# A change to a kernel

A Trainium2 kernel in raw Bass. Each change is traced through the code before it is run; then its result is given, and at the end why.

## The inputs

From the reference program:

~~~python
D_MODEL = 1024
BATCH = 1
SEQ = 128
DEPTH = 1
DEC_BATCH = 1
DEC_SEQ = 512
PAST_LEN = 128
GRID_W = 64
N_HEADS = 8
QK_DIM = 64
V_DIM = 2 * QK_DIM
QK_COLS = N_HEADS * 2 * QK_DIM
V_COLS = N_HEADS * V_DIM
AXIS_DIM = QK_DIM // 2
ROPE_BASE = 10000.0
CONV_W = D_MODEL
CONV_K = 3
N_GROUPS = 4
EXPERTS_PER_GROUP = 4
N_EXPERTS = N_GROUPS * EXPERTS_PER_GROUP
TOP_K = 2
D_EXPERT = 512
Q_BLOCK = 128
IN_COLS = 3 * CONV_W + 2 * QK_COLS + V_COLS + 2 * D_MODEL
EPS = 1e-6
kernel_name = "hybrid_diffusion_conv_diffattn_hmoe_step"
_drawn_inputs = setup_inputs
def setup_inputs(seed: int = 0) -> dict:
    key = jax.random.key(seed)
    ks = jax.random.split(key, 32)
    f32 = jnp.float32
    def nrm(k, shape, scale=1.0):
        return jax.random.normal(k, shape, f32) * scale
    d = D_MODEL
    return {
        "x_prompt": nrm(ks[0], (BATCH, SEQ, d)),
        "x_sample": nrm(ks[1], (DEC_BATCH, DEC_SEQ, d)),
        "cache_k": nrm(ks[2], (DEC_BATCH, DEPTH, PAST_LEN, N_HEADS, 2, QK_DIM)),
        "cache_v": nrm(ks[3], (DEC_BATCH, DEPTH, PAST_LEN, N_HEADS, V_DIM)),
        "c": nrm(ks[4], (DEC_BATCH, d)),
        "c_ctx": nrm(ks[5], (d,)),
        "w_ada": nrm(ks[6], (DEPTH, d, 6 * d), d ** -0.5),
        "b_ada": nrm(ks[7], (DEPTH, 6 * d), 0.02),
        "norm1_g": 1.0 + nrm(ks[8], (DEPTH, d), 0.02),
        "w_in": nrm(ks[9], (DEPTH, d, IN_COLS), d ** -0.5),
        "conv_w": nrm(ks[10], (DEPTH, CONV_K, CONV_W), CONV_K ** -0.5),
        "w_conv_out": nrm(ks[11], (DEPTH, CONV_W, d), CONV_W ** -0.5),
        "q_norm_g": 1.0 + nrm(ks[12], (DEPTH, QK_DIM), 0.02),
        "k_norm_g": 1.0 + nrm(ks[13], (DEPTH, QK_DIM), 0.02),
        "lambda_q1": nrm(ks[14], (DEPTH, QK_DIM), 0.1),
        "lambda_k1": nrm(ks[15], (DEPTH, QK_DIM), 0.1),
        "lambda_q2": nrm(ks[16], (DEPTH, QK_DIM), 0.1),
        "lambda_k2": nrm(ks[17], (DEPTH, QK_DIM), 0.1),
        "subln_g": 1.0 + nrm(ks[18], (DEPTH, V_DIM), 0.02),
        "w_attn_out": nrm(ks[19], (DEPTH, V_COLS, d), V_COLS ** -0.5),
        "w_o": nrm(ks[20], (DEPTH, d, d), d ** -0.5),
        "norm2_g": 1.0 + nrm(ks[21], (DEPTH, d), 0.02),
        "w_grp": nrm(ks[22], (DEPTH, d, N_GROUPS), d ** -0.5),
        "b_grp": nrm(ks[23], (DEPTH, N_GROUPS), 0.01),
        "w_exp": nrm(ks[24], (DEPTH, d, N_EXPERTS), d ** -0.5),
        "b_exp": nrm(ks[25], (DEPTH, N_EXPERTS), 0.01),
        "w1": nrm(ks[26], (DEPTH, N_EXPERTS, d, D_EXPERT), d ** -0.5),
        "w3": nrm(ks[27], (DEPTH, N_EXPERTS, d, D_EXPERT), d ** -0.5),
        "w2": nrm(ks[28], (DEPTH, N_EXPERTS, D_EXPERT, d), D_EXPERT ** -0.5),
    }
def setup_inputs(seed=0):
    import zlib
    import numpy as np
    out = dict(_drawn_inputs(seed))
    spreads = {}
    factors = {'q_norm_g': 6.288,
     'k_norm_g': 2.826,
     'lambda_q1': 8.0,
     'lambda_q2': 4.457,
     'lambda_k2': 3.253,
     'subln_g': 13.319,
     'b_grp': 15.51,
     'b_exp': 14.283,
     'cache_k': 8.0,
     'cache_v': 8.0,
     'norm2_g': 3.943}
    for name, (base, spread) in spreads.items():
        noise = np.random.default_rng([zlib.crc32(name.encode()), seed]).standard_normal(out[name].shape)
        drawn = base * np.exp(spread * noise) if base else spread * noise
        out[name] = __import__('jax').numpy.asarray(drawn.astype(out[name].dtype))
    for name, factor in factors.items():
        out[name] = (out[name] * factor).astype(out[name].dtype)
    return out
~~~

## The kernel

This version passes the check below. Parts that the changes do not touch are left out, as marked.

~~~python
import math
from contextlib import ExitStack
import numpy as np
import concourse.bass as bass
from concourse import mybir
P = 128
D = 1024
N_LAT = 512
N_CTX = 128
T = N_LAT + N_CTX
NT = T // P
CTX = NT - 1
KT = D // P
HEADS = 8
QK = 64
GROUP_HEADS = 4
GROUPS = HEADS // GROUP_HEADS
GW = GROUP_HEADS * P
KEYS = T
KCOLS = KEYS + N_CTX
EXPERTS = 16
EGROUPS = 4
PER_GROUP = EXPERTS // EGROUPS
FF = 512
SLOTS = 128
SLOT_BITS = 7
CHUNKS = T // SLOTS
CH = 4096
PAIR_ROWS = 1024
PAIRS_ALL = 2 * PAIR_ROWS
W_SLOTS = 4
EPS = 1e-6
LAM_INIT = 0.8 - 0.6 * math.exp(0.0)
SM_SCALE = 1.0 / math.sqrt(QK)
BIG = 1e30
COL = {}
for _name, _n in (("b_ada", 48), ("g1", 8), ("g2", 8), ("conv", 24), ("subln", 1), ("cT", 16), ("tokid", NT)):
    COL[_name] = (sum(n for _, n in COL.values()), _n)
COLS = sum(n for _, n in COL.values())
ROW = {}
for _name, _n in (("qg", 64), ("kg", 64), ("lam", 256), ("b_route", 20), ("desc", 4), ("ebase", 16)):
    ROW[_name] = (sum(n for _, n in ROW.values()), _n)
ROWS = sum(n for _, n in ROW.values())
def weight_chunks():
    names = [("ada", n) for n in range(4)]
    for g in range(GROUPS):
        names += [("in", 6 + g), ("in", 8 + g), ("in", 10 + g)]
        names += [("ada", 4 + 4 * g + n) for n in range(4)]
    for c in range(2):
        names += [("in", 2 + c), ("in", 4 + c), ("in", c)]
    for c in range(2):
        names += [("in", 12 + c), ("conv", c), ("in", 14 + c), ("attn", c)]
    return names + [("o", 0), ("o", 1)]
def psum_jobs():
    def ada(lo):
        made = []
        for n in range(lo, lo + 4):
            made.append(("ada", n, "act"))
            if n > lo:
                made.append(("adaT", n - 1, "dve"))
        return made + [("adaT", lo + 3, "dve")]
# ... lines 62 to 87 left out
    last = NT - 1
    jobs += [("rank", last - 1, "dve"), ("x2T", 2 * last + 1, "act"), ("logitT", last, "act"), ("route", last, "dve"), ("rank", last, "dve")]
    return jobs + [("count", 0, "dve")]
JOBS = psum_jobs()
INDEX = {(kind, n): j for j, (kind, n, _) in enumerate(JOBS)}
EMPTIED = []
# ... lines 94 to 97 left out
CHUNK_LIST = weight_chunks()
CHUNK = {name: n for n, name in enumerate(CHUNK_LIST)}
PAIRS = 4
ORDER = [PER_GROUP * (k % EGROUPS) + k // EGROUPS for k in range(EXPERTS)]
XG = 4
# ... lines 103 to 116 left out
def build(nc, io):
    f32, i32, u32 = mybir.dt.float32, mybir.dt.int32, mybir.dt.uint32
    ALU, ACT, AX = mybir.AluOpType, mybir.ActivationFunctionType, mybir.AxisListType.X
    mult, add, sub = ALU.mult, ALU.add, ALU.subtract
    with ExitStack() as ctx:
        def sb(name, cols, dt=f32, rows=P):
            return ctx.enter_context(nc.sbuf_tensor(name, [rows, cols], dt))
        def sem(name):
            return ctx.enter_context(nc.semaphore(name))
# ... lines 126 to 131 left out
        ident = sb("ident", P)
# ... lines 133 to 144 left out
        sm = sb("softmax_stats", 4 * 8)
# ... lines 146 to 161 left out
        Z = 10240
        def at(off, n, rows_=P):
            return arena[0:rows_, off:off + n]
        hT = at(0, KT * T).rearrange("p (k t) -> p k t", k=KT)
        o_tok = at(5120, NT * D).rearrange("p (i n) -> p i n", i=NT)
# ... lines 167 to 170 left out
        amix = [at(Z + 11264 + 640 * b, 640) for b in range(2)]
        aT = [at(Z + 12544 + 640 * b, 640) for b in range(2)]
# ... lines 173 to 183 left out
        PADW = T + 4
# ... lines 185 to 209 left out
        xgT = at(4096, 1024).rearrange("p (k s) -> p k s", k=KT)
        sg = at(Z, 512)
        hh = at(Z + 512, 512)
        hhT = at(Z + 1024, 512).rearrange("p (k s) -> p k s", k=4)
        acc_lat = [at(Z + 1536 + 1024 * b, 1024) for b in range(2)]
        acc_ctx = [at(Z + 8192 + 1024 * b, 1024) for b in range(2)]
        gated = at(Z + 7168, 1024)
        gate2 = at(Z + 5120, 2048).rearrange("p (v n) -> p v n", v=2)
        slot = [ring[:, CH * s:CH * (s + 1)] for s in range(W_SLOTS)]
        gu_slot = [slot[2], slot[3], slot[0], slot[1]]
        psum = ctx.enter_context(nc.psum_tensor("psum", [P, 4096], f32))
        pair = [psum[:, 1024 * j:1024 * (j + 1)] for j in range(PAIRS)]
        table_psum = pair[PAIRS - 1][:, 512:512 + EXPERTS * CHUNKS]
        weight_psum = pair[PAIRS - 2][:, 512:512 + EXPERTS * CHUNKS]
        def col(name):
            return cols[:, COL[name][0]:COL[name][0] + COL[name][1]]
        def row(name):
            return rows[:, ROW[name][0]:ROW[name][0] + ROW[name][1]]
        rows_dram, h2_dram = io["rows_scratch"], io["h2_scratch"]
        def chunk_src(name):
            kind, n = name
            w = {"ada": io["w_ada"], "in": io["w_in"], "conv": io["w_conv_out"], "attn": io["w_attn_out"], "o": io["w_o"]}[kind]
            return w[:, 512 * n:512 * (n + 1)].rearrange("(k p) n -> p k n", p=P)
        def up_src(w, e):
            return w[e].rearrange("(k p) n -> p k n", p=P)
        def down_src(e):
            return io["w2"][e].rearrange("(k p) n -> p k n", p=P)
        s_cols, s_rows, s_rope, s_rwts = sem("cols_loaded"), sem("rows_loaded"), sem("rope_loaded"), sem("router_loaded")
        s_x = sem("x_loaded")
        s_kc = [sem(f"cached_k_loaded{g}") for g in range(GROUPS)]
        s_vc = [sem(f"cached_v_loaded{g}") for g in range(GROUPS)]
        s_w = [sem(f"weights_loaded{s}") for s in range(W_SLOTS)]
        s_job = sem("psum_job_done")
        s_emptied = {"dve": sem("emptied_by_dve"), "act": sem("emptied_by_act")}
        s_pool, s_dve, s_act = sem("pool_steps"), sem("dve_steps"), sem("act_steps")
        s_const = sem("constants_made")
        s_silu, s_siluc = sem("silu_act"), sem("silu_c_made")
        s_mod1 = sem("mod1_ready")
        s_xss, s_xsd, s_xrs, s_xn = sem("x_squares"), sem("x_sqrt"), sem("x_rstd"), sem("xn_ready")
        s_lamx, s_lame = sem("lam_sums"), sem("lam_exp")
        s_ropek = sem("rope_tables")
        s_sq, s_ss, s_sd, s_zn, s_m1, s_zr = (sem(n) for n in ("qk_squares", "qk_sums", "qk_sqrt", "qk_normed", "qk_cos_part", "qk_roped"))
        s_nk, s_nv = sem("new_k_stored"), sem("new_v_stored")
        s_tail = sem("first_scores_tail")
        s_scores, s_max, s_exp, s_mix = sem("scores"), sem("maxes"), sem("exps"), sem("mixed_probs")
        s_aTp, s_aT, s_pv, s_o = sem("probs_transposed"), sem("probsT_copied"), sem("pv_done"), sem("o_copied")
        s_oss, s_osd, s_on = sem("o_squares"), sem("o_sqrt"), sem("o_normed")
        s_rowpack, s_rowsT, s_rowsout = sem("rowpack_ready"), sem("rowsT_copied"), sem("rows_stored")
        s_g1rows, s_m2rows, s_g2rows = sem("gate1_rows"), sem("mod2_rows"), sem("gate2_rows")
        s_uT, s_ccp = sem("conv_ready"), sem("cc_ready")
        s_gc, s_ga, s_mixT = sem("gate_conv"), sem("gate_attn"), sem("merged")
        s_x2 = sem("x2_ready")
        s_x2ss, s_x2sum, s_x2sd, s_h2, s_h2out = sem("x2_squares"), sem("x2_sums"), sem("x2_sqrt"), sem("h2_ready"), sem("h2_stored")
        s_rpart = sem("router_bias_parts")
        s_rexp_in, s_rexp, s_mask, s_hot = sem("route_exp_in"), sem("route_exp"), sem("masks_ready"), sem("one_hots_ready")
        s_ramp, s_table, s_pairs, s_meta = sem("ramp_made"), sem("table_summed"), sem("slot_pairs_ready"), sem("meta_ready")
        s_slot = sem("slot_tokens_ready")
        s_xg = [sem(f"tokens_gathered{b}") for b in range(XG)]
# ... lines 268 to 279 left out
        def emptied(eng, j):
            who, count = EMPTIED[j]
            eng.wait_ge(s_emptied[who], count)
        def job_done(eng, kind, n):
            eng.wait_ge(s_job, INDEX[(kind, n)] + 1)
        def job_psum(kind, n):
            return pair[INDEX[(kind, n)] % PAIRS]
        def more_chunks(eng, body):
            eng.wait_ge(s_meta, 1)
            total = eng.value_load(meta[0:1, 32:33], min_val=0, max_val=EXPERTS * CHUNKS)
            with eng.If(total > 0):
                with eng.Fori(0, EXPERTS) as e:
                    count = eng.value_load(meta[0:1, bass.ds(e, 1)], min_val=0, max_val=T)
                    base = eng.value_load(meta[0:1, bass.ds(e + 16, 1)], min_val=0, max_val=EXPERTS * CHUNKS)
                    with eng.Fori(1, CHUNKS) as c:
                        with eng.If(count > c * SLOTS):
                            body(e, c, base + c - 1)
        @block.sync
        def _(sp):
            sp.dma_start(cols[:, :], io["cols"]).then_inc(s_cols, 16)
            sp.dma_start(rows[:, :], io["rows"].to_broadcast([P, ROWS])).then_inc(s_rows, 16)
            def load_chunk(n):
                if n >= W_SLOTS:
                    sp.wait_ge(s_job, last_use(CHUNK_LIST[n - W_SLOTS]) + 1)
                sp.dma_start(slot[n % W_SLOTS].rearrange("p (k n) -> p k n", k=KT), chunk_src(CHUNK_LIST[n])).then_inc(s_w[n % W_SLOTS], 16)
# ... lines 305 to 318 left out
            def mod_row(dst, r):
                return sp.dma_start(dst, rows_dram[8 * r:8 * (r + 1), :].rearrange("a b -> (a b)").unsqueeze(0).to_broadcast([P, D]))
# ... lines 321 to 329 left out
            def load_gate_up(e, b):
                for j, w in enumerate((io["w1"], io["w3"])):
                    sp.dma_start(gu_slot[2 * b + j].rearrange("p (k n) -> p k n", k=KT), up_src(w, e)).then_inc(s_wgu[b], 16)
            def load_down(e, b):
                sp.dma_start(down[b].rearrange("p (k n) -> p k n", k=4), down_src(e)).then_inc(s_wd[b], 16)
# ... lines 335 to 342 left out
            sp.wait_ge(s_xg[0], 16)
            sp.dma_start(io["y_prompt"], x_sb[:, D * CTX:D * NT]).then_inc(s_outx, 16)
            load_down(ORDER[0], 0)
            emptied(sp, INDEX[("wo", 2 * NT - 1)])
# ... lines 347 to 357 left out
            def more(e, c, k):
                sp.wait_ge(s_d, k * 2 + 2 * EXPERTS)
                for j, w in enumerate((io["w1"], io["w3"])):
                    sp.dma_start(gu_slot[j].rearrange("p (k n) -> p k n", k=KT), up_src(w, e)).then_inc(s_ofw, 16)
                sp.dma_start(down[0].rearrange("p (k n) -> p k n", k=4), down_src(e)).then_inc(s_ofw, 16)
# ... lines 363 to 367 left out
            with sp.If(job > 0):
                sp.wait_ge(s_ofst, job)
                sp.sem_inc(s_ofst, 1)
            sp.wait_ge(s_nk, 16 * GROUPS)
            sp.wait_ge(s_nv, 16 * GROUPS)
        @block.gpsimd
        def _(pool):
            steps = [0]
            def link(ins):
                steps[0] += 1
                ins.then_inc(s_pool, 1)
                pool.wait_ge(s_pool, steps[0])
# ... lines 380 to 387 left out
            for z in range(2 * NT * GROUPS):
# ... lines 389 to 391 left out
                if zz == 0:
                    if g:
                        emptied(pool, INDEX[("kcT", g - 1)])
                        pool.wait_ge(s_pv, 20 * g)
                    pool.dma_start(kc, io["cache_k"][:, GW * g:GW * (g + 1)]).then_inc(s_kc[g], 16)
                    pool.dma_start(v_sb[:, 4, :], io["cache_v"][:, GW * g:GW * (g + 1)]).then_inc(s_vc[g], 16)
# ... lines 398 to 417 left out
            def gather(b, index, signal):
                nc.gpsimd.indirect_dma_start(xg[b], None, h2_dram, bass.IndirectOffsetOnAxis(ap=index, axis=0)).then_inc(signal, 16)
            def take_rows(b, lat, ctx_, signal):
                nc.gpsimd.indirect_dma_start(acc_lat[b], None, io["y_sample"], bass.IndirectOffsetOnAxis(ap=lat, axis=0),
                                             bounds_check=N_LAT - 1, oob_is_err=False).then_inc(signal, 16)
                nc.gpsimd.indirect_dma_start(acc_ctx[b], None, io["y_prompt"], bass.IndirectOffsetOnAxis(ap=ctx_, axis=0),
                                             bounds_check=N_CTX - 1, oob_is_err=False).then_inc(signal, 16)
            def put_lat(b, lat, signal):
                nc.gpsimd.indirect_dma_start(io["y_sample"], bass.IndirectOffsetOnAxis(ap=lat, axis=0), acc_lat[b], None,
                                             bounds_check=N_LAT - 1, oob_is_err=False).then_inc(signal, 16)
            def put_ctx(b, ctx_, signal):
                nc.gpsimd.indirect_dma_start(io["y_prompt"], bass.IndirectOffsetOnAxis(ap=ctx_, axis=0), acc_ctx[b], None,
                                             bounds_check=N_CTX - 1, oob_is_err=False).then_inc(signal, 16)
            pool.wait_ge(s_slot, 1)
            pool.wait_ge(s_h2out, 16 * NT)
            def column(k):
                return slice(ORDER[k] * CHUNKS, ORDER[k] * CHUNKS + 1)
# ... lines 435 to 473 left out
        def _(act):
            A = nc.scalar.activation
            def evict(kind, n, out, in_, func=ACT.Copy):
                job_done(act, kind, n)
                return A(out, in_, func).then_inc(s_emptied["act"], 1)
            def ada_copy(n):
                if n >= 2:
                    job_done(act, "adaT", n - 2)
                evict("ada", n, ada_rows[n % 2][:, :], job_psum("ada", n)[0:2, 0:512])
# ... lines 483 to 488 left out
            act.wait_ge(s_const, 4)
            A(stat[:, NT:2 * NT], stat[:, 0:NT], ACT.Sqrt, bias=eps[:, :], scale=1.0 / D).then_inc(s_xsd, 1)
            act.wait_ge(s_xrs, 1)
            for i in range(NT):
                A(xn[:, i, :], x_sb[:, D * i:D * (i + 1)], ACT.Copy, scale=stat[:, 2 * NT + i:2 * NT + i + 1]).then_inc(s_xn, 1)
            for n in range(4):
                ada_copy(n)
# ... lines 496 to 504 left out
            def qk_stats(z):
                b = z % 2
                job_done(act, "qk", z)
                if z >= 2:
                    act.wait_ge(s_zr, z - 1)
                A(qk_s[b], job_psum("qk", z)[:, 0:512], ACT.Square).then_inc(s_sq, 1)
                act.wait_ge(s_ss, z + 1)
                A(qkstat[:, 16 * b + 8:16 * b + 16], qkstat[:, 16 * b:16 * b + 8], ACT.Sqrt, bias=eps[:, :], scale=1.0 / QK).then_inc(s_sd, 1)
            def qkT_copy(z):
                g, zz = divmod(z, 2 * NT)
                which, i = divmod(zz, NT)
                src = job_psum("qkT", z)[:, 0:GW].rearrange("p (h t) -> p h t", h=GROUP_HEADS)
                if which == 0:
                    dst = qT[:, :, P * i:P * (i + 1)]
                else:
                    off = P * i if i < CTX else KEYS
                    dst = kT[:, :, off:off + P]
                evict("qkT", z, dst, src)
            for g in range(GROUPS):
# ... lines 524 to 527 left out
                def v_copy(i):
                    if i == CTX and g:
                        act.wait_ge(s_nv, 16 * g)
                    ins = evict("v", NT * g + i, v_sb[:, i if i < CTX else 5, :], job_psum("v", NT * g + i)[:, 0:GW])
                    return ins
                v_copy(0)
                qkT_copy(2 * NT * g + 2 * NT - 1)
                evict("kcT", g, kT[:, :, N_LAT:KEYS], job_psum("kcT", g)[:, 0:GW].rearrange("p (h t) -> p h t", h=GROUP_HEADS))
                for i in range(1, NT):
                    v_copy(i)
                for n in range(4):
                    ada_copy(4 + 4 * g + n)
                emptied(act, INDEX[("v", NT * g + CTX)])
                act.dma_start(io["new_v"][:, GW * g:GW * (g + 1)], v_sb[:, 5, :]).then_inc(s_nv, 16)
                def probs_T(n):
                    i = n % NT
                    act.wait_ge(s_aTp, n + 1)
                    if n - 20 * g >= 2:
                        act.wait_ge(s_pv, n - 1)
                    w = KEYS if i < CTX else N_CTX
                    A(aT[n % 2][:, 0:w], psum[:, 3072:3072 + w], ACT.Copy).then_inc(s_aT, 1)
                items = 20
                for m in range(items + 2):
                    n = items * g + m
                    if m >= 2:
                        probs_T(n - 2)
                    if m < items:
                        i = n % NT
                        w = KEYS if i < CTX else N_CTX
                        act.wait_ge(s_max, n + 1)
                        if n >= 2:
                            act.wait_ge(s_mix, n - 1)
                        S = psum[:, 1536 * (n % 2):1536 * (n % 2 + 1)]
                        st = sm[:, 8 * (n % 4):8 * (n % 4) + 8]
                        for c in range(2):
                            last = A(prob[n % 2][:, c, 0:w], S[:, KEYS * c:KEYS * c + w], ACT.Exp, bias=st[:, c:c + 1],
                                     accum_out=st[:, 4 + c:5 + c])
                        last.then_inc(s_exp, 1)
            evict("rowsT", 0, rowpackT[:, :], job_psum("rowsT", 0)[0:64, 0:P])
            act.wait_ge(s_emptied["act"], EMPTIED[INDEX[("rowsT", 0)]][1])
            act.sem_inc(s_rowsT, 1)
            act.wait_ge(s_oss, 1)
            A(ostat[:, 40:80], ostat[:, 0:40], ACT.Sqrt, bias=eps[:, :], scale=1.0 / P).then_inc(s_osd, 1)
            for n in range(KT):
                if n >= 2:
                    job_done(act, "cb", n - 2)
                    emptied(act, INDEX[("cx", n - 2)])
                evict("cc", n, t_cc[n % 2], job_psum("cc", n)[:, 0:T])
            act.wait_ge(s_rowsout, 16)
            for j in range(2 * NT):
                i, half = divmod(j, 2)
                job_done(act, "oT", j)
                A(oT[:, 4 * half:4 * half + 4, P * i:P * (i + 1)], job_psum("oT", j)[:, 0:512].rearrange("p (h t) -> p h t", h=4),
                  ACT.Copy, scale=rowpack[:, 0:1]).then_inc(s_emptied["act"], 1)
            for n in range(KT):
                if n >= 1:
# ... lines 584 to 588 left out
            for j in range(2 * NT):
                i, half = divmod(j, 2)
                act.wait_ge(s_x2, j + 1)
                A(h2[:, i, 512 * half:512 * (half + 1)], x_sb[:, D * i + 512 * half:D * i + 512 * (half + 1)], ACT.Square,
                  accum_out=stat[:, j:j + 1]).then_inc(s_x2ss, 1)
                evict("x2T", j, x2T[:, i, 4 * half:4 * half + 4, :], job_psum("x2T", j)[:, 0:512].rearrange("p (k t) -> p k t", k=4))
                if half:
                    act.wait_ge(s_x2sum, i + 1)
                    A(stat[:, 3 * NT + i:3 * NT + i + 1], stat[:, 2 * NT + i:2 * NT + i + 1], ACT.Sqrt, bias=eps[:, :],
                      scale=1.0 / D).then_inc(s_x2sd, 1)
                    evict("logitT", i, logitT[i % 2], job_psum("logitT", i)[0:20, 0:P])
            act.wait_ge(s_h2, NT)
            act.dma_start(h2_dram[P * CTX:P * NT, :], h2[:, CTX, :]).then_inc(s_h2out, 16)
            act.wait_ge(s_rexp_in, 1)
            A(g_exp, g_less, ACT.Exp)
            A(e_exp, e_less, ACT.Exp).then_inc(s_rexp, 1)
            def tokens_T(k):
                act.wait_ge(s_T, k + 1)
                A(xgT.rearrange("p k s -> p (k s)"), psum[:, 0:1024], ACT.Copy).then_inc(s_xgT, 1)
            def gate(k):
                act.wait_ge(s_gu, k + 1)
                A(sg, psum[:, 1024:1536], ACT.Silu).then_inc(s_sg, 1)
            def hidden_T(k):
                act.wait_ge(s_HT, k + 1)
                A(hhT.rearrange("p k s -> p (k s)"), psum[:, 2048:2560], ACT.Copy).then_inc(s_hhT, 1)
            tokens_T(0)
            gate(0)
# ... lines 616 to 623 left out
            def more(e, c, k):
                tokens_T(k + EXPERTS)
                gate(k + EXPERTS)
                hidden_T(k + EXPERTS)
            more_chunks(act, more)
        @block.vector
        def _(dve):
            V = nc.vector
            steps = [0]
            def link(ins):
                steps[0] += 1
                ins.then_inc(s_dve, 1)
                dve.wait_ge(s_dve, steps[0])
# ... lines 637 to 639 left out
            def ada_copy(n):
                job_done(dve, "adaT", n)
                V.tensor_tensor(mod[:, 8 * n:8 * n + 8].rearrange("p (n v) -> p n v", v=2),
                                job_psum("adaT", n)[:, 0:8].rearrange("p (n v) -> p n v", v=2),
                                col("b_ada")[:, 4 * n:4 * n + 4].unsqueeze(2).to_broadcast([P, 4, 2]), add).then_inc(s_emptied["dve"], 1)
# ... lines 645 to 662 left out
            C = ropet[:, 0:256].rearrange("p (i d) -> p i d", i=4)
            S = ropet[:, 256:512].rearrange("p (i x a f) -> p i x a f", i=4, x=2, a=2)
# ... lines 665 to 677 left out
            def qk_norm(z):
                g, zz = divmod(z, 2 * NT)
                which, i = divmod(zz, NT)
                b = z % 2
                ss, sd, rs = (qkstat[:, 16 * b:16 * b + 8], qkstat[:, 16 * b + 8:16 * b + 16], qkstat[:, 16 * b:16 * b + 8])
                dve.wait_ge(s_sq, z + 1)
                V.reduce_sum(ss, qk_s[b].rearrange("p (s d) -> p s d", d=QK), axis=AX).then_inc(s_ss, 1)
                dve.wait_ge(s_sd, z + 1)
                link(V.reciprocal(rs, sd))
                if z >= 2:
                    dve.wait_ge(s_zr, z - 1)
                ins = V.tensor_tensor(qk_n[b].rearrange("p (s d) -> p s d", d=QK), job_psum("qk", z)[:, 0:512].rearrange("p (s d) -> p s d", d=QK),
                                      rs.unsqueeze(2).to_broadcast([P, 8, QK]), mult)
                ins.then_inc(s_emptied["dve"], 1)
                emptied(dve, INDEX[("qk", z)])
                if i < CTX:
                    V.tensor_tensor(qk_s[b].rearrange("p (s d) -> p s d", d=QK), qk_n[b].rearrange("p (s d) -> p s d", d=QK),
                                    ropeC[:, 256 * which + 64 * i:256 * which + 64 * (i + 1)].unsqueeze(1).to_broadcast([P, 8, QK]),
                                    mult).then_inc(s_m1, 1)
                dve.sem_inc(s_zn, 1)
            items = 20
            for g in range(GROUPS):
                for zz in range(2 * NT):
                    qk_norm(2 * NT * g + zz)
                for n in range(4):
                    ada_copy(4 + 4 * g + n)
                def o_copy(n):
                    h, i = divmod(n, NT)
                    dve.wait_ge(s_pv, n + 1)
                    V.tensor_scalar(o_tok[:, i, P * h:P * (h + 1)], psum[:, 3840:3968], sm[:, 8 * (n % 4) + 6:8 * (n % 4) + 7], None,
                                    mult).then_inc(s_o, 1)
                def mix(n):
                    i = n % NT
                    w = KEYS if i < CTX else N_CTX
                    st = sm[:, 8 * (n % 4):8 * (n % 4) + 8]
                    dve.wait_ge(s_exp, n + 1)
                    link(V.reciprocal(st[:, 6:8], st[:, 4:6]))
                    link(V.scalar_tensor_tensor(out=st[:, 2:3], in0=st[:, 7:8], scalar=nl, in1=st[:, 4:5], op0=mult, op1=mult))
                    if n - 20 * g >= 2:
                        dve.wait_ge(s_aTp, n - 1)
                    V.scalar_tensor_tensor(out=amix[n % 2][:, 0:w], in0=prob[n % 2][:, 1, 0:w], scalar=st[:, 2:3],
                                           in1=prob[n % 2][:, 0, 0:w], op0=mult, op1=add).then_inc(s_mix, 1)
                for m in range(items + 3):
                    n = items * g + m
                    if m >= 3:
                        o_copy(n - 3)
                    if m < items:
                        i = n % NT
                        w = KEYS if i < CTX else N_CTX
                        base = 1536 * (n % 2)
                        st = sm[:, 8 * (n % 4):8 * (n % 4) + 8]
                        dve.wait_ge(s_scores, n + 1)
                        S2 = psum[:, base:base + 2 * KEYS].rearrange("p (c k) -> p c k", c=2)[:, :, 0:w]
                        V.reduce_max(st[:, 0:2], S2, axis=AX, negate=True).then_inc(s_max, 1)
                    if 1 <= m <= items:
                        mix(n - 1)
            emptied(dve, INDEX[("adaT", 11)])
            m6 = mod[:, :].rearrange("p (s k v) -> p s v k", s=6, v=2)
            rp = rowpack[:, :].rearrange("p (s v k) -> p s v k", s=4, v=2)
            V.tensor_copy(rp[:, 0], m6[:, 2])
            V.scalar_tensor_tensor(out=rp[:, 1], in0=m6[:, 4], scalar=1.0, in1=col("g2").unsqueeze(1).to_broadcast([P, 2, KT]), op0=add, op1=mult)
            V.tensor_copy(rp[:, 2], m6[:, 3])
            V.tensor_copy(rp[:, 3], m6[:, 5]).then_inc(s_rowpack, 1)
            dve.wait_ge(s_rowpack, 1)
            dve.wait_ge(s_rwts, 16)
            rw = rwts[:, :].rearrange("p (k n) -> p k n", k=KT)
            for v in range(2):
                link(V.tensor_tensor(rw_fold[:, v], rw, rp[:, 2, v].unsqueeze(2).to_broadcast([P, KT, 20]), mult))
                link(V.reduce_sum(r_part[:, 20 * v:20 * (v + 1)], rw_fold[:, v].rearrange("p k n -> p n k"), axis=AX))
                link(V.tensor_tensor(rw_fold[:, v], rw, rp[:, 1, v].unsqueeze(2).to_broadcast([P, KT, 20]), mult))
            dve.sem_inc(s_rpart, 1)
            job_done(dve, "rbias", 0)
            V.tensor_tensor(r_bias.rearrange("p (v n) -> p v n", v=2), job_psum("rbias", 0)[:, 0:40].rearrange("p (v n) -> p v n", v=2),
                            row("b_route").unsqueeze(1).to_broadcast([P, 2, 20]), add).then_inc(s_emptied["dve"], 1)
            emptied(dve, INDEX[("v", NT * GROUPS - 1)])
            for i in range(NT):
                for half in range(2):
                    tmp = qk_s[half]
                    o_v = o_tok[:, i, 512 * half:512 * (half + 1)]
                    link(V.tensor_tensor(tmp, o_v, o_v, mult))
                    last = V.reduce_sum(ostat[:, 8 * i + 4 * half:8 * i + 4 * half + 4], tmp.rearrange("p (h n) -> p h n", h=4), axis=AX)
            last.then_inc(s_oss, 1)
            dve.wait_ge(s_osd, 1)
            link(V.reciprocal(ostat[:, 0:40], ostat[:, 40:80]))
            for i in range(NT):
                ov = o_tok[:, i, :].rearrange("p (h n) -> p h n", h=HEADS)
                V.tensor_tensor(ov, ov, ostat[:, 8 * i:8 * i + 8].unsqueeze(2).to_broadcast([P, HEADS, P]), mult).then_inc(s_on, 1)
            job_done(dve, "rowsT", 0)
            link(V.tensor_scalar(rowpack[:, 0:1], col("subln"), 1.0 - LAM_INIT, None, mult))
            def pads():
                for b in range(2):
                    for c in (0, N_LAT + 1, N_LAT + 2, T + 3):
                        last = V.memset(t_m[b][:, c:c + 1], 0.0)
                return last
            dve.wait_ge(s_nk, 16 * GROUPS)
            dve.wait_ge(s_nv, 16 * GROUPS)
            link(pads())
            w = col("conv")
            for n in range(KT):
# ... lines 777 to 780 left out
                V.tensor_tensor(t_m[b][:, 1:N_LAT + 1], ps[:, 0:N_LAT], t_cc[b][:, 0:N_LAT], mult)
                V.tensor_tensor(t_m[b][:, N_LAT + 3:T + 3], ps[:, N_LAT:T], t_cc[b][:, N_LAT:T], mult).then_inc(s_emptied["dve"], 1)
                emptied(dve, INDEX[("cx", n)])
                link(V.tensor_scalar(t_cv[b], t_m[b][:, 1:643], w[:, 8 + n:9 + n], None, mult))
# ... lines 785 to 788 left out
                V.tensor_tensor(uT[:, n, 0:N_LAT], ps[:, 0:N_LAT], t_cv[b][:, 0:N_LAT], mult)
                V.tensor_tensor(uT[:, n, N_LAT:T], ps[:, N_LAT:T], t_cv[b][:, N_LAT + 2:T + 2], mult).then_inc(s_emptied["dve"], 1)
            for n in range(KT):
                emptied(dve, INDEX[("gc", n)])
# ... lines 793 to 806 left out
            def residual(j):
                i, n = divmod(j, 2)
                if j:
                    dve.wait_ge(s_x2, j)
                job_done(dve, "wo", j)
                V.tensor_tensor(t_wo, job_psum("wo", j)[:, 0:512], gate1[:, int(i == CTX), 512 * n:512 * (n + 1)],
                                mult).then_inc(s_emptied["dve"], 1)
                emptied(dve, INDEX[("wo", j)])
                xs = x_sb[:, D * i + 512 * n:D * i + 512 * (n + 1)]
                V.tensor_tensor(xs, xs, t_wo, add).then_inc(s_x2, 1)
            def rstd(i):
                return stat[:, 4 * NT + i:4 * NT + i + 1]
            def x2_rstd(i):
                dve.wait_ge(s_x2ss, 2 * i + 2)
                V.tensor_tensor(stat[:, 2 * NT + i:2 * NT + i + 1], stat[:, 2 * i:2 * i + 1], stat[:, 2 * i + 1:2 * i + 2],
                                add).then_inc(s_x2sum, 1)
                dve.wait_ge(s_x2sd, i + 1)
                link(V.reciprocal(rstd(i), stat[:, 3 * NT + i:3 * NT + i + 1]))
            def h2_scaled(i):
                dve.wait_ge(s_m2rows, 64)
                link(V.scalar_tensor_tensor(out=h2[:, i, :], in0=x_sb[:, D * i:D * (i + 1)], scalar=rstd(i),
                                            in1=mod2[:, 0, int(i == CTX), :], op0=mult, op1=mult))
            def h2_shifted(i):
                V.tensor_tensor(h2[:, i, :], h2[:, i, :], mod2[:, 1, int(i == CTX), :], add).then_inc(s_h2, 1)
            def tile_masks(i):
                return rt[i][:, 0:32].rearrange("p (j e) -> p j e", j=2)
            def tile_both(i):
                return rt[i][:, 32:48]
            def tile_upto(i):
                return rt[i][:, 48:64]
            def tile_ranks(i):
                return rt[i][:, 64:66]
            def tile_places(i):
                return rt[i][:, 66:68]
# ... lines 841 to 911 left out
            dve.wait_ge(s_table, NT)
            V.tensor_scalar(idxp[:, :], table_psum, float(PAIRS_ALL), None, add).then_inc(s_pairs, 1)
            dve.wait_ge(s_pairs, 1)
            V.tensor_scalar(idx[:, :], idxp[:, :], PAIR_ROWS - 1, None, ALU.bitwise_and).then_inc(s_slot, 1)
            job_done(dve, "count", 0)
            V.tensor_copy(counts, job_psum("count", 0)[:, 0:16]).then_inc(s_emptied["dve"], 1)
            link(V.tensor_scalar(idx_lat[:, :], idxp[:, :], PAIRS_ALL + PAIR_ROWS - 1, None, ALU.bitwise_and))
            V.tensor_scalar(idx_ctx[:, :], idx_lat[:, :], N_LAT, None, ALU.bitwise_xor)
            dve.wait_ge(s_slot, 1)
            V.tensor_scalar(is_ctx[:, :], idx[:, :], float(N_LAT), None, ALU.is_ge).then_inc(s_rows_of, 1)
            dve.wait_ge(s_rexp, 1)
            gsum, whole = sums[:, 0:NT], sums[:, NT:2 * NT]
# ... lines 924 to 954 left out
            def hidden(k, weight):
                dve.wait_ge(s_sg, k + 1)
                V.scalar_tensor_tensor(out=hh, in0=psum[:, 1536:2048], scalar=weight, in1=sg,
                                       op0=mult, op1=mult).then_inc(s_hh, 1)
            def slot_gates(flag):
                V.scalar_tensor_tensor(out=gated, in0=gate2[:, 1, :], scalar=flag, in1=gate2[:, 0, :], op0=mult,
                                       op1=add).then_inc(s_gate, 1)
            def add_rows(k, b, landed=None):
                dve.wait_ge(s_gate, k + 1)
                for half in range(2):
                    dve.wait_ge(s_d, k * 2 + (half + 1))
                    part = gated[:, 512 * half:512 * (half + 1)]
                    V.tensor_tensor(part, psum[:, 2560 + 512 * half:3072 + 512 * half], part, mult).then_inc(s_prod, 1)
                    dve.wait_ge(s_prod, k * 2 + (half + 1))
                    if landed is not None:
# ... lines 970 to 982 left out
            def more(e, c, k):
                hidden(k + EXPERTS, w_now)
                dve.wait_ge(s_y, k + EXPERTS)
                slot_gates(ctx_now[:, 0:1])
                add_rows(k + EXPERTS, 0)
            more_chunks(dve, more)
        @block.tensor
        def _(pe):
            mm, tr = nc.tensor.matmul, nc.tensor.transpose
            def open_job(kind, n):
                j = INDEX[(kind, n)]
                if j >= PAIRS:
                    emptied(pe, j - PAIRS)
                return pair[j % PAIRS]
            def chunk(name):
                n = CHUNK[name]
                pe.wait_ge(s_w[n % W_SLOTS], 16 * (n // W_SLOTS + 1))
                return slot[n % W_SLOTS].rearrange("p (k n) -> p k n", k=KT)
# ... lines 1001 to 1003 left out
            def ada(n):
                ps = open_job("ada", n)
                w = chunk(("ada", n))
                for k in range(KT):
                    last = mm(ps[0:2, 0:512], sc[:, k, :], w[:, k, :], start=(k == 0), stop=(k == KT - 1))
                last.then_inc(s_job, 1)
            def ada_T(n):
                ps = open_job("adaT", n)
                emptied(pe, INDEX[("ada", n)])
                for t in range(4):
                    last = tr(ps[:, 2 * t:2 * t + 2], ada_rows[n % 2][:, P * t:P * (t + 1)], ident[0:2, 0:2])
                last.then_inc(s_job, 1)
            def ada_all(lo):
                for n in range(lo, lo + 4):
                    ada(n)
                    if n > lo:
                        ada_T(n - 1)
                ada_T(lo + 3)
# ... lines 1022 to 1030 left out
            def tok_job(kind, n, w, i):
                ps = open_job(kind, n)
                for k in range(KT):
                    last = mm(ps[:, 0:512], hT[:, k, P * i:P * (i + 1)], w[:, k, :], start=(k == 0), stop=(k == KT - 1))
                last.then_inc(s_job, 1)
            def qk_T(z):
                ps = open_job("qkT", z)
                pe.wait_ge(s_zr, z + 1)
                for h in range(GROUP_HEADS):
                    last = tr(ps[:, P * h:P * (h + 1)], qk_r[z % 2][:, P * h:P * (h + 1)], ident[:, :])
                last.then_inc(s_job, 1)
            items = 20
            for g in range(GROUPS):
# ... lines 1044 to 1064 left out
                def scores(n):
                    m = n - items * g
                    h, i = divmod(m, NT)
                    if n >= 2:
                        pe.wait_ge(s_exp, n - 1)
                    base = 1536 * (n % 2)
                    if i == CTX:
                        parts = ((0, 0, N_CTX, KEYS), (1, 0, N_CTX, KEYS))
                    else:
                        parts = ((0, 512, 640, 512), (1, 384, 640, 384), (0, 0, 512, 0), (1, 0, 384, 0))
                    for j, (c, lo, hi, key) in enumerate(parts):
                        if j == 3:
                            pe.wait_ge(s_tail, n + 1 - n // NT)
                        q = qT[64 * c:64 * (c + 1), h, P * i:P * (i + 1)]
                        last = mm(psum[:, base + KEYS * c + lo:base + KEYS * c + hi], q,
                                  kT[64 * c:64 * (c + 1), h, key:key + hi - lo], start=True, stop=True)
                        if j == 0 and i != CTX:
                            last.then_inc(s_tail, 1)
                    last.then_inc(s_scores, 1)
                for n in range(3):
                    scores(items * g + n)
                for m in range(items):
                    n = items * g + m
                    h, i = divmod(m, NT)
                    tiles = range(NT) if i < CTX else range(1)
                    pe.wait_ge(s_mix, n + 1)
                    if m >= 1:
                        pe.wait_ge(s_o, n)
                    for j in tiles:
                        last = tr(psum[:, 3072 + P * j:3072 + P * (j + 1)], amix[n % 2][:, P * j:P * (j + 1)], ident[:, :])
                    last.then_inc(s_aTp, 1)
                    if m + 3 < items:
                        scores(n + 3)
                    pe.wait_ge(s_aT, n + 1)
                    for j in tiles:
                        vt = v_sb[:, j if i < CTX else 5, P * h:P * (h + 1)]
                        last = mm(psum[:, 3840:3968], aT[n % 2][:, P * j:P * (j + 1)], vt, start=(j == 0), stop=(j == len(tiles) - 1))
                    last.then_inc(s_pv, 1)
                pe.wait_ge(s_o, items * (g + 1))
            ps = open_job("rowsT", 0)
            pe.wait_ge(s_rowpack, 1)
            tr(ps[0:64, 0:P], rowpack[:, :], ident[:, :]).then_inc(s_job, 1)
            ps = open_job("rbias", 0)
            pe.wait_ge(s_rpart, 1)
            mm(ps[:, 0:40], ones[:, :], r_part, start=True, stop=True).then_inc(s_job, 1)
            def feat_job(kind, n, w, src):
                ps = open_job(kind, n)
                for lo, hi in ((0, N_LAT), (N_LAT, T)):
                    for k in range(KT):
                        last = mm(ps[:, lo:hi], w[:, k, P * (n % 4):P * (n % 4 + 1)], src[:, k, lo:hi], start=(k == 0), stop=(k == KT - 1))
                last.then_inc(s_job, 1)
            for n in range(KT):
# ... lines 1117 to 1119 left out
            for j in range(2 * NT):
                i, half = divmod(j, 2)
                ps = open_job("oT", j)
                pe.wait_ge(s_on, i + 1)
                for h in range(4):
                    hd = 4 * half + h
                    last = tr(ps[:, P * h:P * (h + 1)], o_tok[:, i, P * hd:P * (hd + 1)], ident[:, :])
                last.then_inc(s_job, 1)
            emptied(pe, INDEX[("cb", KT - 1)])
# ... lines 1129 to 1134 left out
            def wo_part(j, ps, part):
                i, n = divmod(j, 2)
                w = chunk(("o", n))
                for k in range(4 * part, 4 * part + 4):
                    last = mm(ps[:, 0:512], mixT[:, k, P * i:P * (i + 1)], w[:, k, :], start=(k == 0), stop=(k == KT - 1))
                return last
            def x2_T(j):
                i, half = divmod(j, 2)
                ps = open_job("x2T", j)
                pe.wait_ge(s_x2, j + 1)
                for t in range(4):
                    lo = D * i + 512 * half + P * t
                    last = tr(ps[:, P * t:P * (t + 1)], x_sb[:, lo:lo + P], ident[:, :])
                last.then_inc(s_job, 1)
            def logit_T(i):
                ps = open_job("logitT", i)
                for half in range(2):
                    emptied(pe, INDEX[("x2T", 2 * i + half)])
                    for k in range(4 * half, 4 * half + 4):
                        last = mm(ps[0:20, 0:P], rw_fold[:, int(i == CTX), k, :], x2T[:, i, k, :], start=(k == 0), stop=(k == KT - 1))
                last.then_inc(s_job, 1)
            def route(i):
                ps = open_job("route", i)
                emptied(pe, INDEX[("logitT", i)])
                tr(ps[:, 0:20], logitT[i % 2], ident[0:20, 0:20]).then_inc(s_job, 1)
            def rank(i):
                ps = open_job("rank", i)
                pe.wait_ge(s_mask, i + 1)
                last = mm(ps[:, 0:16], tri[:, :], rt[i][:, 32:48], start=True, stop=(i == 0))
                if i:
                    last = mm(ps[:, 0:16], ones[:, :], rt[i - 1][:, 48:64], start=False, stop=True)
                last.then_inc(s_job, 1)
            def table(i):
                pe.wait_ge(s_hot, i + 1)
                for j in range(2):
                    last = mm(table_psum, slot_hot[i][:, j, :], pair_hot[i % 2][:, j, :], start=(i == 0 and j == 0),
                              stop=(i == NT - 1 and j == 1))
                last.then_inc(s_table, 1)
# ... lines 1173 to 1194 left out
            pe.wait_ge(s_rexp_in, 1)
            mm(ps[:, 0:16], ones[:, :], rt[NT - 1][:, 48:64], start=True, stop=True).then_inc(s_job, 1)
            emptied(pe, INDEX[("count", 0)])
            def tokens_T(k, gathered, value, b):
                pe.wait_ge(gathered, value)
                for t in range(KT):
                    last = tr(psum[:, P * t:P * (t + 1)], xg[b][:, P * t:P * (t + 1)], ident[:, :])
                last.then_inc(s_T, 1)
            def gate_up(k, loaded, value, b):
                pe.wait_ge(s_xgT, k + 1)
                pe.wait_ge(loaded, value)
                for j in range(2):
                    w = gu_slot[2 * b + j].rearrange("p (k n) -> p k n", k=KT)
                    for t in range(KT):
                        last = mm(psum[:, 1024 + 512 * j:1536 + 512 * j], xgT[:, t, :], w[:, t, :], start=(t == 0), stop=(t == KT - 1))
                last.then_inc(s_gu, 1)
            def hidden_T(k):
                pe.wait_ge(s_hh, k + 1)
                for t in range(4):
                    last = tr(psum[:, 2048 + P * t:2048 + P * (t + 1)], hh[:, P * t:P * (t + 1)], ident[:, :])
                last.then_inc(s_HT, 1)
            def down_proj(k, loaded, value, b, first=False):
                pe.wait_ge(s_hhT, k + 1)
                if not first:
                    pe.wait_ge(s_prod, k * 2)
                if loaded is not None:
                    pe.wait_ge(loaded, value)
                w = down[b].rearrange("p (k n) -> p k n", k=4)
                for half in range(2):
                    for t in range(4):
                        last = mm(psum[:, 2560 + 512 * half:3072 + 512 * half], hhT[:, t, :], w[:, t, 512 * half:512 * (half + 1)],
                                  start=(t == 0), stop=(t == 3))
                    last.then_inc(s_d, 1)
# ... lines 1228 to 1256 left out
            def more(e, c, k):
                tokens_T(k + EXPERTS, s_ofx, (k + 1) * 48, 0)
                gate_up(k + EXPERTS, s_ofw, (k + 1) * 48, 0)
                hidden_T(k + EXPERTS)
                down_proj(k + EXPERTS, None, 0, 0)
            more_chunks(pe, more)
def rope_tables():
    grid_w, axis = 64, QK // 2
    tok = np.arange(N_LAT)
    pos = np.stack([tok // grid_w, tok % grid_w], axis=1).astype(np.float32)
    inv = (1.0 / (np.float32(10000.0) ** (np.arange(0, axis, 2, dtype=np.float32) / np.float32(axis)))).astype(np.float32)
    ang = pos[:, :, None, None] * inv[None, None, None, :]
    cos = np.broadcast_to(np.cos(ang), (N_LAT, 2, 2, 16)).reshape(4, P, 64)
    sin = (np.sin(ang) * np.array([-1.0, 1.0], np.float32)[None, None, :, None]).reshape(4, P, 64)
    return np.ascontiguousarray(np.stack([cos, sin]).transpose(2, 0, 1, 3).reshape(P, 512).astype(np.float32))
def kernel(**inputs):
# ... lines 1273 to 1276 left out
    def by_partition(a):
        return a.reshape(-1, P).T
# ... lines 1279 to 1293 left out
    io = {name: nc.dram_tensor("in_" + name, a.shape, f32, kind="ExternalInput").ap() for name, a in arrays.items()}
    outs = {"y_prompt": (N_CTX, D), "y_sample": (N_LAT, D), "new_k": (P, D), "new_v": (P, D)}
    for name, shape in outs.items():
        io[name] = nc.dram_tensor(name, shape, f32, kind="ExternalOutput").ap()
    for name, shape, dt in (("rows_scratch", (64, P), f32), ("h2_scratch", (T, D), f32), ("y_scratch", (PAIRS_ALL, D), f32),
                            ("table_scratch", (SLOTS, EXPERTS * CHUNKS), u32)):
        io[name] = nc.dram_tensor(name, shape, dt, kind="Internal").ap()
# ... lines 1301 to 1305 left out
~~~

## The check

Each version is built for the chip and then run in the instruction-level simulator with its race detector on. The run must end, and the outputs must be finite and agree with the reference within bounds. A version can fail by a data race, a semaphore race, a deadlock, NaN or inf, wrong values, a read of memory that it has not written, or a refusal by the build. The simulator fills memory that was never written with NaN and refuses most reads of bytes that still belong to an earlier tile. The race detector takes semaphore waits and drains, with what follows from them, as order. Queue order serves between TensorE's matmuls and transposes, except in the row-tile case below; on another engine it does not order a compute instruction's write after an earlier compute instruction's read, whatever the distance. It also counts as data races, when nothing orders them, two engines on one PSUM bank and 32-partition quadrant, reads included; two matmuls from different row tiles of one tiling mode into one bank and quadrant; and two Pool instructions in which different Q7 cores both read or both write the same 16 partitions, the cores being counted from each operand's start partition. A wait on an engine's compute instruction covers its earlier compute instructions. Most reads of SBUF or PSUM bytes last written under another tensor's name are refused, padding included.

## Change 1, to the kernel above

~~~diff
--- before.py
+++ after.py
@@ -252,6 +252,7 @@
         s_nk, s_nv = sem("new_k_stored"), sem("new_v_stored")
         s_tail = sem("first_scores_tail")
         s_scores, s_max, s_exp, s_mix = sem("scores"), sem("maxes"), sem("exps"), sem("mixed_probs")
+        s_lastTp, s_lastT = sem("last_probs_transposed"), sem("last_probsT_copied")
         s_aTp, s_aT, s_pv, s_o = sem("probs_transposed"), sem("probsT_copied"), sem("pv_done"), sem("o_copied")
         s_oss, s_osd, s_on = sem("o_squares"), sem("o_sqrt"), sem("o_normed")
         s_rowpack, s_rowsT, s_rowsout = sem("rowpack_ready"), sem("rowsT_copied"), sem("rows_stored")
@@ -544,8 +545,11 @@
                     act.wait_ge(s_aTp, n + 1)
                     if n - 20 * g >= 2:
                         act.wait_ge(s_pv, n - 1)
-                    w = KEYS if i < CTX else N_CTX
+                    w = N_LAT if i < CTX else N_CTX
                     A(aT[n % 2][:, 0:w], psum[:, 3072:3072 + w], ACT.Copy).then_inc(s_aT, 1)
+                def last_probs_T(n):
+                    act.wait_ge(s_lastTp, n + 1 - n // NT)
+                    A(aT[n % 2][:, N_LAT:KEYS], psum[:, 3072:3072 + N_CTX], ACT.Copy).then_inc(s_lastT, 1)
                 items = 20
                 for m in range(items + 2):
                     n = items * g + m
@@ -560,9 +564,13 @@
                         S = psum[:, 1536 * (n % 2):1536 * (n % 2 + 1)]
                         st = sm[:, 8 * (n % 4):8 * (n % 4) + 8]
                         for c in range(2):
+                            if c == 1 and m >= 2 and (n - 2) % NT < CTX:
+                                last_probs_T(n - 2)
                             last = A(prob[n % 2][:, c, 0:w], S[:, KEYS * c:KEYS * c + w], ACT.Exp, bias=st[:, c:c + 1],
                                      accum_out=st[:, 4 + c:5 + c])
                         last.then_inc(s_exp, 1)
+                    elif (n - 2) % NT < CTX:
+                        last_probs_T(n - 2)
             evict("rowsT", 0, rowpackT[:, :], job_psum("rowsT", 0)[0:64, 0:P])
             act.wait_ge(s_emptied["act"], EMPTIED[INDEX[("rowsT", 0)]][1])
             act.sem_inc(s_rowsT, 1)
@@ -1088,15 +1096,19 @@
                     h, i = divmod(m, NT)
                     tiles = range(NT) if i < CTX else range(1)
                     pe.wait_ge(s_mix, n + 1)
-                    if m >= 1:
-                        pe.wait_ge(s_o, n)
-                    for j in tiles:
+                    for j in tiles[0:4]:
                         last = tr(psum[:, 3072 + P * j:3072 + P * (j + 1)], amix[n % 2][:, P * j:P * (j + 1)], ident[:, :])
                     last.then_inc(s_aTp, 1)
                     if m + 3 < items:
                         scores(n + 3)
                     pe.wait_ge(s_aT, n + 1)
+                    if i < CTX:
+                        tr(psum[:, 3072:3200], amix[n % 2][:, P * 4:P * 5], ident[:, :]).then_inc(s_lastTp, 1)
+                    if m >= 1:
+                        pe.wait_ge(s_o, n)
                     for j in tiles:
+                        if j == 4:
+                            pe.wait_ge(s_lastT, n + 1 - n // NT)
                         vt = v_sb[:, j if i < CTX else 5, P * h:P * (h + 1)]
                         last = mm(psum[:, 3840:3968], aT[n % 2][:, P * j:P * (j + 1)], vt, start=(j == 0), stop=(j == len(tiles) - 1))
                     last.then_inc(s_pv, 1)
~~~

### Trace

1. Diff in order.
 - Two semaphores are added, `s_lastTp` (PE to ACT) and `s_lastT` (ACT to PE).
 - ACT `probs_T`: `w` drops from 640 to 512 for non-context items, and so does its read of psum columns from 3072.
 - New ACT `last_probs_T(n)`: reads psum 3072:3200 and writes `aT[n % 2][:, 512:640]`.
 - ACT loop: it is called between the two Exps of item n for item n-2, and in an `elif` for m = 20, 21.
 - PE: `wait_ge(s_o, n)` moves from before the transposes to before the PV matmuls. Transpose j=4 moves from psum 3584:3712 to 3072:3200, after `s_aT`. The j=4 PV matmul waits on `s_lastT`.

2. Geometry. NT=5, CTX=4, KEYS=640, and a bank is 512 fp32. Scores use 0:3072, banks 0-5. Columns 3072:3584 are bank 6, and 3840:3968 lie in bank 7. The old j=4 transpose was in bank 7; the new one is in bank 6. `probs_T` with w=512 reads exactly bank 6. `tiles[0:4]` of `range(5)` gives 0..3, and of `range(1)` gives 0.

3. Do the counts agree? `s_lastTp` rises once per item with n%5<4. After item n that is n+1-n//5: n=0 gives 1, n=3 gives 4, n=5 gives 5 (items 0-3 and 5), n=18 gives 16, n=20 gives 17 (16 from group 0 plus one), n=38 gives 32. `s_lastT` follows the same sequence. ACT's calls: m=2..19 serve n-2=0..17 less 4, 9, 14; the `elif`, aligned with `if m < items`, serves 18 at m=20 and skips 19 at m=21. That makes 15+1=16 per group. Each semaphore has one incrementing engine, in order, and no clears. The counts match.

4. Bank 6 on item n. PE writes 3072:3584 and increments `s_aTp`; ACT reads after `wait_ge(s_aTp, n + 1)` and increments `s_aT`; PE waits `s_aT` n+1 and only then writes 3072:3200. ACT reads that after `s_lastTp`. The next PE write to bank 6 is the transposes of item n+1, behind PE's own `wait_ge(s_lastT, n + 1 - n // NT)` at j=4. On a context item there is no fifth transpose, and the `s_aT` wait covers the sole read. No DVE instruction in the attention loop touches bank 6. Every handover there has a wait.

5. Bank 7 now holds only the PV result. DVE's `o_copy(n-1)` reads 3840:3968 and increments `s_o`. PE issues PV(n) after `wait_ge(s_o, n)` for m>=1. At m=0 of group 1, PE has already passed `wait_ge(s_o, items * (g + 1))`. At m=0 of group 0, the original code wrote bank 7 still earlier, by its j=4 transpose, without `s_o`, so PV comes no sooner than that write. While DVE reads bank 7, the early transposes write only bank 6. The Trainium skill's PSUM page makes a collision a matter of bank and quadrant, so different banks do not collide.

6. Did the moved `s_o` wait also protect `scores(n + 3)`? That writes the score area of parity (n+1)%2, last read by `reduce_max` and Exp of item n+1. `scores` waits `s_exp >= n+2`, meaning Exps through item n+1 are done, and ACT's Exp of n+1 itself waited `s_max` n+2. Both reads are therefore covered without `s_o`. The row-tile protection through `s_tail` is inside `scores` and unchanged.

7. Accumulation bits. PV starts with start=True at j=0 in bank 7 and continues to j=4; between j=3 and j=4 stands only a wait. The late transpose is issued before PV j=0, in bank 6. By the PSUM page's zero region, one bank by the quadrants written, it cannot clear PV's bits.

8. `amix` reuse is the suspicious one: `s_aTp` no longer covers the fifth transpose, yet `mix(n)` waits `s_aTp >= n-1` before overwriting `amix[n % 2][:, 0:w]`, which the late transpose of n-2 reads at 512:640. Is it ordered otherwise? `mix(n)` runs in DVE step m=n+1 (local numbers). For n=2 that is m=3, where `o_copy(0)` comes first and waits `s_pv >= 1`. Generally `o_copy(n-2)` waits `s_pv >= n-1`, signalled by the last PV matmul of n-2, and a wait on a PE instruction covers earlier ones, the late transpose among them. Middle: mix(10) follows the wait for PV(8). Last: mix(19) at m=20 follows PV(17). In group 1, mix(20) and mix(21) follow `o_copy(19)` of group 0, with `s_pv` at 20. The gap closes through `s_pv`.

9. `aT` reuse. `last_probs_T(n)` writes `aT[n % 2][:, 512:640]`, last read by PV(n-2). ACT's preceding `probs_T(n)` waited `s_pv >= n-1`. For n=20 there is no such wait, but `s_aTp` 21 comes from a transpose after PV(18), and covers it. Within item n, 0:512 and 512:640 are disjoint, and together they are the 640 columns PV reads. PV j=0..3 wait `s_aT`, j=4 waits `s_lastT`; the context item reads only 0:128, which `probs_T` writes. No column is read unwritten, and the tensor name stays the arena's.

10. Deadlock. ACT in step n stands between two Exps until the late transpose of n-2. PE needs for it: `s_mix` n-1, from DVE step n-1, which needs Exp n-2; `scores(n+1)`, which needs `s_exp` n, finished in ACT step n-1; and `s_aT` n-1, given at the start of ACT step n. PE must also have finished PV(n-3): `s_o` n-3 from `o_copy(n-4)` in DVE step n-1, and `s_lastT` for n-3 from ACT step n-1. None needs Exp n.
 Ahead of it in step n, ACT waits `s_max` n+1, whose `reduce_max` follows `o_copy(n-3)`, hence PV(n-3), already shown reachable. Start: at step 2, `scores(2)` needs only `s_exp` 1. End: for item 18 no scores follow; ACT's m=20 gives `s_aT` 19, PE transposes, ACT copies; m=21 handles 19. No cycle appears.

11. Signals around the inserted ACT copy. `last` is not rebound by the helper, so `s_exp` stays on the second Exp and, being later on ACT, covers the first. `prob` and `st` keep their `s_mix` protection. `accum_out` of the first Exp goes to st column 4 and the second to column 5; the intervening Copy has no accumulator output.

12. Legality and leaving the loop. The new transpose is fp32 128x128 from SBUF into one PSUM bank; the new copy is ACT reading fp32 PSUM, writing SBUF. After the group, PE has passed `s_aT`, `s_lastT` and `s_o` for all items, so later jobs in `pair[3]` meet no live reader. Two semaphores more is small beside the 256 on the core that the skill's overview gives, of which some are reserved.

13. Weighing. No fault was found. The riskiest new access is the late read of `amix[n % 2][:, 512:640]`, no longer covered by `s_aTp`; `dve.wait_ge(s_pv, n + 1)` inside `o_copy`, called ahead of `mix` in the same DVE step, closes it. The forecast is that the version passes, with the omitted lines as the remaining uncertainty.

Verdict before the run: it passes the check (chance of passing: 92 in 100).

### Result

The version passed the check. It also gave the right result on a Trainium2 chip.

## Why change 1 passed

A near version failed with a data race:

~~~text
PsumBankConflict: PSUM bank conflict (core 0): PE WRITE(psum) and the earlier Activation READ(psum) both use PSUM bank 7, partitions 0-31, and nothing orders them: the earlier instruction is Activation instruction #75 and engine PE is only synchronized with Activation instructions through #74.
Prior Instruction I-1056 : ACT Activation wait:S[pv_done]>=1 out=[dt.float32@arena_set+5120:[[27648, 128], [1, 128]]] in=[dt.float32@psum_set+3840:[[4096, 128], [1, 128]], 0, dt.float32@softmax_stats_set+6:[[32, 128], [1, 1]], 0] func=ActivationFunctionType.Copy  update:S[o_copied]++1
[cut]
~~~

From that version to this one (the hunks that bear on the fault; 4 others are left out):

~~~diff
--- before.py
+++ after.py
@@ -220,6 +220,4 @@
         psum = ctx.enter_context(nc.psum_tensor("psum", [P, 4096], f32))
         pair = [psum[:, 1024 * j:1024 * (j + 1)] for j in range(PAIRS)]
-        def out_psum(n):
-            return psum[:, 3840 + P * (n % 2):3968 + P * (n % 2)]
         table_psum = pair[PAIRS - 1][:, 512:512 + EXPERTS * CHUNKS]
         weight_psum = pair[PAIRS - 2][:, 512:512 + EXPERTS * CHUNKS]
@@ -547,17 +546,14 @@
                     if n - 20 * g >= 2:
                         act.wait_ge(s_pv, n - 1)
-                    w = KEYS if i < CTX else N_CTX
+                    w = N_LAT if i < CTX else N_CTX
                     A(aT[n % 2][:, 0:w], psum[:, 3072:3072 + w], ACT.Copy).then_inc(s_aT, 1)
-                def o_copy(n):
-                    h, i = divmod(n, NT)
-                    act.wait_ge(s_pv, n + 1)
-                    A(o_tok[:, i, P * h:P * (h + 1)], out_psum(n), ACT.Copy, scale=sm[:, 8 * (n % 4) + 6:8 * (n % 4) + 7]).then_inc(s_o, 1)
+                def last_probs_T(n):
+                    act.wait_ge(s_lastTp, n + 1 - n // NT)
+                    A(aT[n % 2][:, N_LAT:KEYS], psum[:, 3072:3072 + N_CTX], ACT.Copy).then_inc(s_lastT, 1)
                 items = 20
-                for m in range(items + 3):
+                for m in range(items + 2):
                     n = items * g + m
-                    if 2 <= m < items + 2:
+                    if m >= 2:
                         probs_T(n - 2)
-                    if m >= 3:
-                        o_copy(n - 3)
                     if m < items:
                         i = n % NT
@@ -710,4 +710,9 @@
                 for n in range(4):
                     ada_copy(4 + 4 * g + n)
+                def o_copy(n):
+                    h, i = divmod(n, NT)
+                    dve.wait_ge(s_pv, n + 1)
+                    V.tensor_scalar(o_tok[:, i, P * h:P * (h + 1)], psum[:, 3840:3968], sm[:, 8 * (n % 4) + 6:8 * (n % 4) + 7], None,
+                                    mult).then_inc(s_o, 1)
                 def mix(n):
                     i = n % NT
@@ -721,6 +726,8 @@
                     V.scalar_tensor_tensor(out=amix[n % 2][:, 0:w], in0=prob[n % 2][:, 1, 0:w], scalar=st[:, 2:3],
                                            in1=prob[n % 2][:, 0, 0:w], op0=mult, op1=add).then_inc(s_mix, 1)
-                for m in range(items + 1):
+                for m in range(items + 3):
                     n = items * g + m
+                    if m >= 3:
+                        o_copy(n - 3)
                     if m < items:
                         i = n % NT
@@ -1093,5 +1097,5 @@
                     tiles = range(NT) if i < CTX else range(1)
                     pe.wait_ge(s_mix, n + 1)
-                    for j in tiles:
+                    for j in tiles[0:4]:
                         last = tr(psum[:, 3072 + P * j:3072 + P * (j + 1)], amix[n % 2][:, P * j:P * (j + 1)], ident[:, :])
                     last.then_inc(s_aTp, 1)
@@ -1099,9 +1103,13 @@
                         scores(n + 3)
                     pe.wait_ge(s_aT, n + 1)
-                    if m >= 2:
-                        pe.wait_ge(s_o, n - 1)
+                    if i < CTX:
+                        tr(psum[:, 3072:3200], amix[n % 2][:, P * 4:P * 5], ident[:, :]).then_inc(s_lastTp, 1)
+                    if m >= 1:
+                        pe.wait_ge(s_o, n)
                     for j in tiles:
+                        if j == 4:
+                            pe.wait_ge(s_lastT, n + 1 - n // NT)
                         vt = v_sb[:, j if i < CTX else 5, P * h:P * (h + 1)]
-                        last = mm(out_psum(n), aT[n % 2][:, P * j:P * (j + 1)], vt, start=(j == 0), stop=(j == len(tiles) - 1))
+                        last = mm(psum[:, 3840:3968], aT[n % 2][:, P * j:P * (j + 1)], vt, start=(j == 0), stop=(j == len(tiles) - 1))
                     last.then_inc(s_pv, 1)
                 pe.wait_ge(s_o, items * (g + 1))
~~~

Bank 7 is the tight place. `o_copy` reads `psum[:, 3840:3968]` while PE runs ahead, and this change moves the `s_o` wait behind the early transposes. It holds because no PE write to bank 7 is left before the wait. The fifth transpose now goes to `psum[:, 3072:3200]` in bank 6, after `pe.wait_ge(s_aT, n + 1)`. PV, the only attention write left in bank 7, stands after `if m >= 1: pe.wait_ge(s_o, n)`, which covers `o_copy(n-1)`.

The near version put outputs in two 128-column blocks of the same bank (`out_psum`) and waited only `if m >= 2: pe.wait_ge(s_o, n - 1)`. Its message names the Activation read waiting `pv_done>=1`, which is `o_copy(0)` on 3840. The PE write is likely PV(1) at 3968: it had no `s_o` wait. `probs_T(1)`, just before `o_copy(0)` on ACT, is likely #74, the last one PE had waited for through `s_aT`. Transposes of item 1 precede `probs_T(1)`, so they are not the pair.

The rule is in the message and in the Trainium skill's PSUM page: two engines on one bank and quadrant need an order, even at disjoint columns.

The other new risk, `amix` 512:640 read late, is closed by `o_copy(n-2)` waiting for PV(n-2) before `mix(n)`.

The trace in hindsight. The forecast was right. Steps 4 and 5 decide the banks and step 8 the `amix` reuse; the counts in step 3 recount correctly.

Step 9 is false in "last read by PV(n-2)": when n-2 is a context item, as for n=6, PV(4) reads only columns 0:128, and 512:640 was last read by PV(2). The wait still covers it.

Step 5 is incomplete at m=0. It leans on the original code for group 0, and for group 1 on a wait that precedes that group's own PSUM jobs. The printed order fills this: DVE's `ada_copy` calls precede `mix`, and ACT's evictions precede `probs_T`, so `s_mix` and `s_aT` cover them.

The pass settles the deadlock doubt of step 10 and the omitted lines for this check.

To carry over. When a wait on a PSUM reader is moved later or loosened, list every access of the waiting engine to that bank, reads included, at any column, and check that each still follows the wait or another that covers that reader. When a read moves past its old signal, find which later signal now frees the buffer.
